# A change to a kernel

A Trainium2 kernel in raw Bass. Each change is traced through the code before it is run; then its result is given, and at the end why.

## The inputs

From the reference program:

~~~python
D_MODEL = 1024
BATCH = 1
SEQ = 512
DEPTH = 1
N_META = 16
EPS = 1e-6
POOL_WINDOWS = (2, 4, 8, 16)
N_POOL_GROUPS = 4
D_POOL = D_MODEL // 2
POOL_GROUP = D_POOL // N_POOL_GROUPS
N_HEADS = 8
D_LAT = D_MODEL // 8
N_IDX_HEADS = 8
D_IDX = 32
INDEX_SCALE = (N_IDX_HEADS ** -0.5) * (D_IDX ** -0.5)
ATTN_SCALE = D_LAT ** -0.5
Q_BLOCK = 128
TOP_K_MAX = 256
D_CONV = D_MODEL // 2
CONV_WIDTH = 3
N_BRANCH = 3
D_FF = -(-8 * D_MODEL // (3 * 256)) * 256
SPLITS = (D_POOL, N_HEADS * D_LAT, D_LAT, N_IDX_HEADS * D_IDX, D_IDX,
          N_IDX_HEADS, D_CONV, D_CONV, D_CONV, N_BRANCH * D_MODEL)
N_IN = sum(SPLITS)
PLE_DIM = 256
HEAD_DIM = 64
FOX_HEADS = 8
SB_HEADS = 8
FOX_WIDTH = FOX_HEADS * HEAD_DIM
SB_WIDTH = SB_HEADS * HEAD_DIM
D_FF_2 = 2816
FORGET_BIAS_INIT = 2.0
IN_SIZES = (FOX_WIDTH, FOX_WIDTH, FOX_WIDTH, FOX_HEADS, SB_WIDTH, SB_WIDTH, SB_WIDTH, D_MODEL, D_MODEL)
IN_WIDTH = 3 * FOX_WIDTH + FOX_HEADS + 3 * SB_WIDTH + 2 * D_MODEL
def setup_inputs(seed=0):
    out = dict(first_inputs(seed))
    for name, value in second_inputs(seed + 1).items():
        if name != "x":
            out[name + "_2"] = value
    return out
def setup_inputs(seed=0):
    import zlib
    import numpy as np
    out = dict(_drawn_inputs(seed))
    spreads = {}
    factors = {'b_gate': 8.0,
     'kv_norm_g': 3.856,
     'ffn1_norm_2': 2.801,
     'forget_bias_2': 45.992,
     'q_norm_2': 8.0,
     'k_norm_2': 8.0,
     'ffn2_norm_2': 3.363,
     'ple_norm_2': 54.576}
    for name, (base, spread) in spreads.items():
        noise = np.random.default_rng([zlib.crc32(name.encode()), seed]).standard_normal(out[name].shape)
        drawn = base * np.exp(spread * noise) if base else spread * noise
        out[name] = __import__('jax').numpy.asarray(drawn.astype(out[name].dtype))
    for name, factor in factors.items():
        out[name] = (out[name] * factor).astype(out[name].dtype)
    return out
~~~

## The kernel

This version passes the check below. Parts that the changes do not touch are left out, as marked.

~~~python
from contextlib import ExitStack
import concourse.bass as bass
from concourse import mybir
F32 = mybir.dt.float32
F32R = mybir.dt.float32r
ACT = mybir.ActivationFunctionType
ALU = mybir.AluOpType
AX = mybir.AxisListType
P = 128
D = 1024
DK = D // P
T = 512
META = 16
# ... lines 14 to 16 left out
QB = T // P
# ... lines 18 to 20 left out
HEADS = 8
# ... lines 22 to 45 left out
STEPS, _n = [], 0
for _third in range(84):
    _k = 1 if 0 < _third <= 40 or 40 < _third < 82 and _third % 3 != 1 else 0
    STEPS.append(range(_n, _n + _k))
# ... lines 50 to 69 left out
def build(nc, I, out):
    with ExitStack() as ctx:
# ... lines 72 to 91 left out
        ident = sb("ident", [P, P])
# ... lines 93 to 151 left out
        edge = at("edge", 15328, [META, 2, META])
# ... lines 153 to 194 left out
        ps = ctx.enter_context(nc.psum_tensor("ps", [P, 8, 512], F32))
# ... lines 196 to 215 left out
        edge_in = sem("edge_in")
# ... lines 217 to 234 left out
        units = ("lg_ready", "mx_done", "exp_done", "p_ready", "pt_ready", "pt_copy_a", "pt_copy_d", "pv_ready", "hi_done", "y_split")
# ... lines 236 to 290 left out
        def _(sp):
            def slot(c, k, w):
                return raw[:, c % 2, 0:k * w].rearrange("p (k n) -> p k n", k=k)
            def load(c, parts, per=0, i=None):
# ... lines 295 to 297 left out
                for dst, src in parts:
                    sp.dma_start(dst, src).then_inc(raw_in[c % 2], 16)
# ... lines 300 to 392 left out
            for j in range(11):
                for third in range(6):
                    for n in STEPS[6 * j + third]:
# ... lines 396 to 400 left out
                    if third == 3:
# ... lines 402 to 431 left out
        def _(pool):
            pool.memset(ident[:], 0.0).then_inc(consts, 1)
# ... lines 434 to 438 left out
            pool.affine_select(out=ident[:], in_=ident[:], compare_op=ALU.not_equal, fill=1.0, base=0, **tri).then_inc(consts, 1)
# ... lines 440 to 536 left out
            def lowered(c, third):
                return (lo_part, 2 * (c - C_SQ - 1) + third) if 0 < third < 3 else (w_lo, c if third == 0 else c + 1)
            B = att["sb"]
            for j in range(14):
                c = C_SQ + j + 1
                for third in range(6):
                    for n in STEPS[6 * j + third]:
# ... lines 544 to 546 left out
                        if h is not None and h < HEADS:
                            stack_low(F, h, qF, kF, qt1, kt1, kt2, *lowered(c, third))
                        elif h is not None:
                            stack_low(B, h - HEADS, qS, kS, sq1, sk1, sk2, *lowered(c, third))
                    if third < 3:
                        low_of_part(c, third)
# ... lines 553 to 559 left out
        def _(pe):
# ... lines 561 to 694 left out
                            cr, k0 = c + 3 * j + r, sum(DOWN_K[:r])
                            pe.wait_ge(w_lo, lin(cr + 1, 6, i))
                            if j == 0:
                                pe.wait_ge(h_split, FK * f + k0 + kn)
                            for t in range(2):
                                if r == 0:
                                    pe.wait_ge(acc_free, lin(2 * (c - 2 + j) + t + 1, 4 * j + 2 * t + 6, i))
                                for k in range(kn):
                                    o = CW * k + P * t
                                    mm = passes(ps[:, bank(c + j, t), :], cr % 2, lambda wt: wt[:, cr % 2, o:o + P],
                                                fh[:, k0 + k, :], fl[:, k0 + k, :], r == 0 and k == 0, r == 2 and k == kn - 1)
                                mm.then_inc(tile_done, 1)
            opening()
            chunk(C_QI, xh, xl, steps=lambda t, k: norm_sums(0, C_QI) if (t, k) == (1, 2) else None)
            def latent_sums():
                pe.wait_ge(consts, 9)
                pe.wait_ge(csq_done, 1)
                for z in range(2):
                    mm = pe.matmul(ps[:, 5 + 2 * z, 0:HALF], ones[:].bitcast(F32), sq[:, HALF * z:HALF * z + HALF], start=True, stop=True)
                mm.then_inc(css_done, 1)
                for q in range(QB):
                    mm = pe.transpose(ps[:, 1, HEADS * q:HEADS * q + HEADS], kw[D_IDX:KW, META + P * q:META + P * q + P],
                                      ident[D_IDX:KW, D_IDX:KW])
                mm.then_inc(wi_turned, 1)
            chunk(C_Q, xh, xl, between=latent_sums)
            def score(n):
                q, h, k0, k1 = SCORES[n]
                if n >= 4:
                    pe.wait_ge(score_acc, n - 3)
                pe.matmul(ps[:, score_bank(n), 0:k1 - k0], qst[:, h, P * q:P * q + P], kst[:, k0:k1],
                          start=True, stop=True).then_inc(s_ready, 1)
            for j in range(3):
                def run(t, k):
                    n = DK * (2 * j + t) + k - SCORE_LEAD
                    if n == 0:
                        pe.wait_ge(qst_dup, 16)
                        pe.wait_ge(qst_lo, 4)
                        pe.wait_ge(ks_dup, 16)
                        pe.wait_ge(ks_lo, 1)
                        pe.wait_ge(wi_done, 1)
                        pe.wait_ge(crt_done, 1)
                    if 0 <= n < len(SCORES):
                        score(n)
                chunk(C_Q + 1 + j, xh, xl, steps=run)
            def turn_latents():
                pe.wait_ge(score_acc, len(SCORES))
                pe.wait_ge(c_done, 1)
                for q in range(QB):
                    pe.transpose(ps[:, 5, P * q:P * q + P], cT[:, P * q:P * q + P], ident[:])
                pe.transpose(ps[0:META, 7, 0:P], cT[:, T:TM], ident[:]).then_inc(c_turned, 1)
            pe.wait_ge(score_acc, len(SCORES) - 2)
            chunk(C_U, xh, xl, full=(True, True), between=turn_latents)
            pe.wait_ge(ctok_done, 2)
            for c in range(C_U + 1, C_CB):
                chunk(c, xh, xl, full=(True, True))
            chunk(C_CB, xh, xl)
            def mix_pools():
                pe.wait_ge(misc_in, 32)
                pe.wait_ge(acc_free, 2 * C_CB)
                for g in range(4):
                    pe.wait_ge(pooled_done, g + 1)
                    pe.matmul(ps[:, 2 * g + 1, :], pwt[:, g, :], pooled[:, g, :], start=True, stop=True).then_inc(mix_done, 1)
            chunk(C_CB + 1, xh, xl, between=mix_pools)
            with pe.Fori(0, 2) as i:
                for q in range(2):
                    c = C_AC + 3 * q
                    chunk(c, xh, xl, 6, i)
                    chunk(c + 1, xh, xl, 6, i)
                    if q == 0:
                        pe.wait_ge(a_split, 4)
                        pe.wait_ge(co_split, 4)
                    pair(c + 2, ah, al, coh, col_, 6, i)
            def attention(A, read, scores, key_tiles, value_piece, bank_left, extra=0):
                def qk(n):
                    if n >= 2:
                        pe.wait_ge(A[read], n - 1)
                    scores(n).then_inc(A["lg_ready"], 1)
                def step(n):
                    if n + 2 < QB * HEADS:
                        qk(n + 2)
# ... lines 775 to 785 stand in the diff
                    if n < QB * HEADS:
                        pe.wait_ge(A["p_ready"], n + 1)
                        key_tiles(n, q).then_inc(A["pt_ready"], 1)
                return qk, step
            A = att["dsa"]
            def dsa_scores(n):
                h, q = divmod(n, QB)
                b, qs_ = 1 + 2 * (n % 2), slice(P * q, P * q + P)
                if not split_scores(n):
                    for z, cs in enumerate(score_parts(n)):
                        mm = pe.matmul(ps[:, b + z, 0:cs.stop - cs.start], qT[:, h, qs_], cT[:, cs], start=True, stop=True)
                    return mm
                pe.wait_ge(q_split, h)
                for z, cs in enumerate(score_parts(n)):
                    o = ps[:, b + z, 0:cs.stop - cs.start]
                    pe.matmul(o, qh[:, h, qs_], cTh[:, cs], start=True, stop=False)
                    pe.matmul(o, qh[:, h, qs_], cTl[:, cs], start=False, stop=False)
                    mm = pe.matmul(o, ath[:, h, qs_], cTh[:, cs], start=False, stop=True)
                return mm
            def dsa_turn(n, q):
# ... lines 806 to 812 stand in the diff
                mm = pe.matmul(o[:, first:T], ctok[:, q, :], pT[:, q, first:T], start=q == 0, stop=False)
                if q == QB - 1:
                    mm = pe.matmul(o[:, seen_from(QB):T], ctok[:, QB, :], pT[:, QB, seen_from(QB):T], start=False, stop=True)
                return mm
            def dsa_split(h):
                if h >= 1:
                    pe.wait_ge(A["y_split"], h)
            pe.wait_ge(ct_split, 1)
            qk, step = attention(A, "mx_done", dsa_scores, dsa_turn, dsa_piece, dsa_split, extra=1)
            pe.wait_ge(acc_free, 2 * (C_GB - 1))
            qk(0)
            qk(1)
            for j in range(4):
                def run(t, k):
                    n = DSA_STEPS.get(2 * DK * j + DK * t + k)
                    if n == 0:
                        pe.wait_ge(acc_free, 2 * C_GB)
                    if n is not None:
                        step(n)
                chunk(C_GB + j, xh, xl, steps=run)
            pe.wait_ge(acc_free, 2 * C_WB - 1)
            with pe.Fori(0, 2) as i:
                for j in range(2):
                    chunk(C_WB + j, ath, atl, 2, i, ready=(att["dsa"]["y_split"], 0),
                          between=None if j else lambda: pe.wait_ge(acc_free, 2 * C_WB))
            with pe.Fori(0, 2) as i:
                for j in range(2):
                    chunk(C_O + j, mh, ml, 2, i, ready=(m_split, 0))
            ffn(0, 1, 1)
            ffn(1, 2, 2)
            chunk(C_FQ, xh, xl, X=3, steps=lambda t, k: norm_sums(3, C_FQ) if (t, k) == SUMS_AT else None)
            def head_sums(n):
                pe.wait_ge(hq_lo, n + 1)
                if n >= 2:
                    pe.wait_ge(hq_rt, n - 1)
                o = ps[:, 5 + 2 * (n % 2), :]
                pe.matmul(o, onesblk[:], hqh[:, n % 2, :], start=True, stop=False)
                pe.matmul(o, onesblk[:], hql[:, n % 2, :], start=False, stop=True).then_inc(hq_ss, 1)
            chunk(C_FQ + 1, xh, xl)
            pe.wait_ge(rs_done, 4)
            for q in range(QB):
                mm = pe.transpose(ps[:, 1, P * q:P * q + P], rs[:, META + P * q:META + P * q + P], ident[:])
            mm.then_inc(rtok_turned, 1)
            head_sums(0)
            head_sums(1)
            def tokens(c, steps=None):
                s = c % 2
                pe.wait_ge(w_lo, c + 1)
                for t in range(2):
                    pe.wait_ge(acc_free, 2 * (c - (1 if c >= C_SQ else 2)) + t + 1)
                    for z in range(2):
                        q = 2 * t + z
                        if c == C_FV and q == 1:
                            pe.wait_ge(rtok_done, 1)
                        o = ps[:, bank(c, t) + z, 0:FW] if c == C_FV else value_tile(c, t, z)
                        for k in range(DK):
                            th, tl = (x[:, k, META + P * q:META + P * q + P] for x in (xh, xl))
                            if c == C_FV:
                                ch, clo = (wt[:, FW * k:FW * k + FW] for wt in (whi_v, wlo_v))
                            else:
                                ch, clo = (wt[:, s, CW * k:CW * k + CW] for wt in (whi, wlo))
                            pe.matmul(o, th, ch, start=k == 0, stop=False)
                            pe.matmul(o, th, clo, start=False, stop=False)
                            mm = pe.matmul(o, tl, ch, start=False, stop=k == DK - 1)
                            if z and k == DK - 1:
                                mm.then_inc(tile_done, 1)
                            if steps and (z, k) in ((0, 4), (1, 2), (1, DK - 1)):
                                steps(t, THIRDS[((0, 4), (1, 2), (1, DK - 1)).index((z, k))])
            def turn_forget():
                pe.wait_ge(ftok_done, QB)
                for q in range(QB):
                    mm = pe.transpose(ps[0:HEADS, 1, P * q:P * q + P], ftok[:, q, :], ident[:])
                mm.then_inc(f_turned, 1)
            tokens(C_FV)
            head_sums(2)
            head_sums(3)
            chunk(C_FK, xh, xl, between=turn_forget)
            chunk(C_FK + 1, xh, xl)
            head_sums(4)
            head_sums(5)
# ... lines 893 to 922 left out
            def value_piece(h, j):
                o, v = ps[:, out_bank(h), P * j:T], values_of(h)
                if j == 0:
                    pe.wait_ge(F["pt_copy_a"], QB * (h + 1))
                    pe.wait_ge(F["pt_copy_d"], QB * (h + 1))
# ... lines 928 to 931 left out
            def second_step(n):
# ... lines 933 to 935 left out
                if n < SCORED:
                    if n >= 2:
                        pe.wait_ge(F["pt_copy_a"], n - 1)
                        pe.wait_ge(F["pt_copy_d"], n - 1)
                    pe.wait_ge(F["p_ready"], n + 1)
                    for j in range(q + 1):
                        mm = pe.transpose(ps[:, turn_bank(n), P * j:P * j + P], pu[:, n % UNITS, P * j:P * j + P], ident[:])
# ... lines 943 to 950 left out
            for j in range(14):
                c = C_SQ + j
                def run(t, k):
                    if k in THIRDS:
                        for n in STEPS[6 * j + 3 * t + THIRDS.index(k)]:
# ... lines 956 to 985 left out
        def _(act):
# ... lines 987 to 1164 left out
            def probabilities(A, n, src, dst):
                act.wait_ge(A["mx_done"], n + 1)
                act.activation(dst, src, ACT.Exp, bias=nmx[:, n:n + 1], scale=-1.0,
# ... lines 1168 to 1275 left out
            act.wait_ge(act_seq, 1)
            act.activation(ft[:], ft[:], ACT.Exp, scale=-1.0).then_inc(act_seq, 1)
            act.wait_ge(act_seq, 2)
            act.activation(ft[:], ft[:], ACT.Ln, bias=ones[0:HEADS, 0:1].bitcast(F32)).then_inc(ft_done, 1)
            act.wait_ge(f_done, 1)
            act.activation(fFs[:], fF[:], ACT.Copy).then_inc(f_hi, 1)
            act.wait_ge(consts, 16)
            for z in range(2):
                act.activation(kt2[z][far(z).start:far(z).start + HEADS, :], fF[:], ACT.Copy).then_inc(f_rows, 1)
            def stack_high(A, h, q, k, q1, k1, read=None):
                z, r = h % 2, near(h)
                if read is not None:
                    act.wait_ge(att["fox"]["lg_ready"], read)
                act.wait_ge(hq_out, 5 + h // 2)
                act.activation(q1[z][r, :], q[r, h // 2, :], ACT.Copy).then_inc(A["st_hi"], 1)
                act.activation(k1[z][r, :], k[r, h // 2, :], ACT.Copy).then_inc(A["st_hi"], 1)
            F = att["fox"]
            high(C_SQ)
            head_square(6, C_FK + 1)
            head_square(7, C_FK + 1)
            head_root(4)
            head_root(5)
            stack_high(F, 0, qF, kF, qt1, kt1)
            stack_high(F, 1, qF, kF, qt1, kt1)
            values_high(C_FV1, 0, vF, 0)
            head_root(6)
            head_root(7)
            values_high(C_FV1, 1, vF, 0)
            def high_part(c, part):
                k0, k1 = part_rows(part)
                if part == 0:
                    act.wait_ge(raw_in[c % 2], raw_level(c, 0, None))
                    act.wait_ge(tile_done, 2 * (c - 1))
                act.activation(whi[:, c % 2, CW * k0:CW * k1], raw[:, c % 2, CW * k0:CW * k1],
                               ACT.Copy).then_inc(hi_part if part < 2 else w_hi, 1)
            def fox_unit(n):
                masked = pu[:, n % UNITS, 0:P * (n % QB + 1)]
                probabilities(F, n, masked, masked)
            def stick_unit(n):
                w = P * (n % QB + 1)
                z = ps[:, 2 * (n % 2) + 1, 0:w]
                act.wait_ge(F["pt_ready"], n - UNITS + 1)
                if n < QB * HEADS + UNITS:
                    act.activation(pu[:, n % UNITS, w - 1:w], zone[:, P:P + 1], ACT.Copy)
                act.wait_ge(F["lg_ready"], n + 1)
                act.activation(pu[:, n % UNITS, 0:w - 1], z[:, 0:w - 1], ACT.Sigmoid).then_inc(beta_done, 1)
                act.wait_ge(beta_done, n - QB * HEADS + 1)
                act.activation(z, z, ACT.Sigmoid, scale=-1.0).then_inc(F["exp_done"], 1)
            def pair_high(i):
                act.wait_ge(F["y_sum"], 2 * i + 2)
                act.activation(outputs_of(i)[0], ysum, ACT.Copy).then_inc(F["hi_done"], 1)
            def second_step(n):
                h, q = divmod(n, QB)
                if n < SCORED:
                    copy_turned(F, n, turn_bank(n), fpTh, 1)
                if n + 2 < QB * HEADS:
                    fox_unit(n + 2)
                    if n + 3 == QB * HEADS:
                        act.preload_act_table_set("sigmoid_and_others")
                elif n + 2 < SCORED:
                    stick_unit(n + 2)
                if n % (2 * QB) == QB and n > QB:
                    pair_high(n // (2 * QB) - 1)
                if q == QB - 1 and h >= 1:
                    act.wait_ge(F["pv_ready"], QB * h)
                    if h >= 2:
                        act.wait_ge(F["y_sum"], h - 1)
                    act.activation(yhalf[0:HEAD_DIM, :], ps[HEAD_DIM:P, out_bank(h - 1), :], ACT.Copy).then_inc(F["o_half"], 1)
                s = stacked_at(n)
                if s is not None and s < HEADS:
                    stack_high(F, s, qF, kF, qt1, kt1, QB * (s - 1))
                elif s is not None:
                    if s == HEADS:
                        act.wait_ge(acc_free, 2 * C_SV)
                        act.wait_ge(f_lo, 2)
                        act.wait_ge(F["st_dup1"], 48 * HEADS // 2)
                    stack_high(B, s - HEADS, qS, kS, sq1, sk1, QB * (s - 1))
            fox_unit(0)
            fox_unit(1)
            B = att["sb"]
            for j in range(14):
                c = C_SQ + j
                for third in range(6):
                    for n in STEPS[6 * j + third]:
                        second_step(n)
                    if C_SV <= c < C_GF and third % 3 == 2:
                        values_high(c, third // 3, vS[c - C_SV], 0)
                    if third < 3:
                        high_part(c + 1, third)
            pair_high(7)
            high(C_MX + 1)
            act.wait_ge(acc_free, 2 * C_MX)
            with act.Fori(0, 2) as i:
                for q in range(2):
                    for kind in range(2):
                        for t in range(2):
                            g = one(gates, lin(DK * kind + 2 * q + t, 4, i))
                            act.activation(g, g, ACT.Sigmoid).then_inc(sig_done, 1)
                    merged(m2h, 2 * q + 1, 0, one(gates, lin(2 * q, 4, i)), 2 * DK, 4, i)
                    merged(m2h, 2 * q + 2, 1, one(gates, lin(2 * q + 1, 4, i)), 2 * DK, 4, i)
                    high(C_MX + q + 2, 2, i)
            project(C_O2, 4, V_F2)
            ffn(2, 4, V_PL)
            root(5)
            for j in range(4):
                c = C_PG + j
                if c + 2 < N_CHUNKS:
                    high(c + 2)
                for t in range(2):
                    act.wait_ge(acc_free, 2 * c + t + 1)
                    act.activation(sg[:, 2 * j + t, :], sg[:, 2 * j + t, :], ACT.Sigmoid).then_inc(sig_done, 1)
                if j == 1:
                    for k in range(2):
                        act.wait_ge(p_in, 16)
                        act.activation(pTh[:, k, :], ptT[:, k, :], ACT.Copy).then_inc(ph_done, 1)
        @block.vector
        def _(dve):
            steps = [0]
            def link(ins):
                ins.then_inc(dve_seq, 1)
                steps[0] += 1
                dve.wait_ge(dve_seq, steps[0])
            def stt(o, a, s, b, op0, op1):
                return dve.scalar_tensor_tensor(o, a, s, b, op0, op1)
            def clear(S):
                if S:
                    dve.wait_ge(ss_done, S)
                dve.memset(ssum[:], 0.0).then_inc(ssum_done, 1)
            def split(X, n, gain, per=0, i=None, lo=META):
                nn = lin(n, per, i)
                dve.wait_ge(xh_done, lin(DK * X + n + 1, per, i))
                stt(one(xl, nn)[:, lo:TM], one(hT, nn)[:, lo:TM], col(vec, lin(gain + n, per, i)),
                    one(xh, nn)[:, lo:TM].bitcast(F32), ALU.mult, ALU.subtract).then_inc(x_split, 1)
            def add_square(S, n, per=0, i=None, lo=META):
                dve.wait_ge(sq_done, lin(DK * S + n + 1, per, i))
                dve.wait_ge(ssum_done, lin(9 * S + 1 + n, per, i))
                dve.tensor_tensor(ssum[:, lo:TM], ssum[:, lo:TM], sq[:, lo:TM], ALU.add).then_inc(ssum_done, 1)
            def feed(S, n, gain, per=0, i=None):
                split(S, n, gain, per, i)
                add_square(S, n, per, i)
                if S == 2:
                    dve.wait_ge(sq2_done, lin(n + 1, per, i))
                    dve.wait_ge(ssum2_done, lin(n + 1, per, i))
                    dve.tensor_tensor(ssum2, ssum2, sq2, ALU.add).then_inc(ssum2_done, 1)
            def root(S):
                dve.wait_ge(rt_done, S + 1)
                dve.reciprocal(rsx, rt[:, META:TM]).then_inc(rs_done, 1)
                dve.wait_ge(rs_done, S + 1)
            def split_sums(S):
                r = ssum[:, META:TM]
                link(dve.tensor_copy(ssh[:], r))
                dve.tensor_tensor(ssl[:], r, ssh[:].bitcast(F32), ALU.subtract).then_inc(sum_split, 1)
            def closing_root():
                r = ssum[:, META:TM]
                dve.wait_ge(rt_done, 3)
                link(dve.reciprocal(r, rt[:, META:TM]))
                link(dve.tensor_tensor(ssum2, r, r, ALU.mult))
                dve.tensor_tensor(ssum2, ssum2, ps[:, bank(C_F[1] + 1, 1) + 1, :], ALU.mult).then_inc(ms2_done, 1)
                dve.wait_ge(rt2_done, 1)
                link(dve.reciprocal(rsx, rt[:, META:TM]))
                dve.tensor_tensor(rsx, rsx, r, ALU.mult).then_inc(rs_done, 1)
                dve.wait_ge(rs_done, 3)
            rsx = rs[:, META:TM]
            rs2 = rs[:].rearrange("p (z t) -> p z t", z=2)
            def done(c, t, per=0, i=None):
                dve.wait_ge(tile_done, lin(2 * c + t + 1, 2 * per, i))
            def scaled(o, c, t, per=0, i=None):
                done(c, t, per, i)
                dve.tensor_tensor(o, ps[0:o.shape[0], bank(c, t), :], rsx[0:o.shape[0]], ALU.mult).then_inc(acc_free, 1)
            def scaled_full(o, c, t):
                done(c, t)
# ... lines 1447 to 1601 left out
                for t in range(2):
                    scaled_full(u[:, 2 * j + t, :], C_U + j, t)
                some_search(5)
                dve.wait_ge(acc_free, 2 * (C_U + j) + 2)
                pool_group(2 * j)
                pool_group(2 * j + 1)
            dve.wait_ge(pooled_done, 4)
            for j in range(2):
                for t in range(2):
                    scaled_full(cc[:, 2 * j + t, :], C_CC + j, t)
                some_search(7)
            for j in range(2):
                for t in range(2):
                    scaled_full(cv[t], C_CU + j, t)
                for t in range(2):
                    g = 2 * j + t
                    dve.wait_ge(acc_free, 2 * (C_CU + j) + t + 1)
                    link(dve.tensor_tensor(cv[t], cv[t], cc[:, g, :], ALU.mult))
                    link(dve.tensor_scalar(cy[:, g, :], cv[t][:, META - 2:TM - 2], vec[:, V_CW + g:V_CW + g + 1], None, ALU.mult))
                    for r in (1, 2):
                        w = V_CW + 4 * r + g
                        link(stt(cy[:, g, :], cv[t][:, META - 2 + r:TM - 2 + r], vec[:, w:w + 1], cy[:, g, :], ALU.mult, ALU.add))
                some_search(5 - 3 * j)
            def gated_conv(c):
                for t in range(2):
                    g = 2 * (c - C_CB) + t
                    if g:
                        dve.wait_ge(co_split, g)
                    scaled(co[:], c, t)
                    dve.wait_ge(acc_free, 2 * c + t + 1)
                    dve.tensor_tensor(co[:], co[:], cy[:, g, :], ALU.mult).then_inc(co_done, 1)
                    dve.wait_ge(coh_done, g + 1)
                    dve.wait_ge(co_done, g + 1)
                    dve.tensor_tensor(col_[:, g, :], co[:], coh[:, g, :].bitcast(F32), ALU.subtract).then_inc(co_split, 1)
            gated_conv(C_CB)
            for g in range(4):
                dve.wait_ge(ah_done, g + 1)
                stt(al[:, g, :], ps[:, 2 * g + 1, :], vec[:, V_PS + g:V_PS + g + 1], ah[:, g, :].bitcast(F32),
                    ALU.mult, ALU.subtract).then_inc(a_split, 1)
            gated_conv(C_CB + 1)
            dve.wait_ge(co_split, 4)
            dve.wait_ge(ct_hi, 1)
            dve.tensor_tensor(cTl[:], cT[:], cTh[:].bitcast(F32), ALU.subtract).then_inc(ct_split, 1)
            for i in range(2):
                for q in range(2):
                    c = C_AC + 3 * q
                    for kind in range(2):
                        for t in range(2):
                            scaled(tmp[:, 2 * kind + t, :], c + kind, t, 6, i)
                        some_search(4)
                    for t in range(2):
                        done(c + 2, t, 6, i)
                        b = bank(c + 2, t)
                        dve.wait_ge(sig_done, lin(4 * q + 2 + t + 1, 8, i))
                        dve.tensor_tensor(tmp[:, t, :], tmp[:, t, :], ps[:, b, :], ALU.mult).then_inc(mul_done, 1)
                        dve.tensor_tensor(tmp[:, 2 + t, :], tmp[:, 2 + t, :], ps[:, b + 1, :], ALU.mult).then_inc(acc_free, 1)
                        dve.wait_ge(mul_done, lin(2 * q + t + 1, 4, i))
                        dve.wait_ge(acc_free, lin(2 * (c + 2) + t + 1, 12, i))
                        dve.tensor_tensor(one(msum, lin(2 * q + t, 4, i)), tmp[:, t, :], tmp[:, 2 + t, :], ALU.add).then_inc(m_done, 1)
                    dve.wait_ge(m_done, lin(2 * q + 2, 4, i))
                    some_search(4)
            some_search(1000)
            def normalise(A, n, probs):
                dve.wait_ge(A["exp_done"], n + 1)
                link(dve.reciprocal(rden[:, n:n + 1], den[:, n:n + 1]))
                dve.tensor_scalar(probs, probs, rden[:, n:n + 1], None, ALU.mult).then_inc(A["p_ready"], 1)
            A = att["dsa"]
            def dsa_unit(n):
                w, b = META + P * (n % QB + 1), 1 + 2 * (n % 2)
                halves = lambda x: x
                logits = ps[:, b:b + 2, :].rearrange("p b k -> p (b k)")[:, 0:w]
                if split_scores(n) and w > 512:
                    halves = lambda x: x.rearrange("p (z k) -> p z k", z=2)
                    logits = ps[:, b:b + 2, 0:HALF]
                dve.wait_ge(A["lg_ready"], n + 1)
                if n >= 2:
                    dve.wait_ge(A["exp_done"], n - 1)
                dve.tensor_tensor_reduce(halves(lm[:, n % 2, 0:w]), logits, halves(sc[:, n % QB, 0:w]), -1.0, 3.0e38, ALU.add, ALU.min,
                                         nmx[:, n:n + 1]).then_inc(A["mx_done"], 1)
            def dsa_edge(n):
# ... lines 1682 to 1688 stand in the diff
                if h >= 1:
                    dve.wait_ge(A["pv_ready"], min(n - QB + 2, QB * h))
                c = seen_from(q + 1)
                dve.tensor_copy(pT[0:META, q + 1, c:c + META], edge[:, n % 2, :]).then_inc(edge_in, 1)
            def query_low(h):
                dve.wait_ge(q_hi, h)
                dve.tensor_tensor(ath[:, h, P:T], qT[:, h, P:T], qh[:, h, P:T].bitcast(F32), ALU.subtract).then_inc(q_split, 1)
            dsa_unit(0)
            dsa_unit(1)
            for n in range(2):
                normalise(A, n, pr[:, n % 2, 0:META + P * (n % QB + 1)])
            for j in range(1, QB + 1):
                link(dve.memset(pT[:, j, seen_from(j):P * j], 0.0))
            query_low(1)
            for slot in range(4 * 2 * DK):
                if slot % DK == DK - 1:
                    scaled(gb[:, slot // DK, :], C_GB + slot // (2 * DK), slot // DK % 2)
                n = DSA_STEPS.get(slot)
                if n is None:
                    continue
                if n + 2 < QB * HEADS:
                    dsa_unit(n + 2)
                if n % QB == QB - 1 and n >= QB:
                    h = n // QB - 1
                    dve.wait_ge(A["hi_done"], h + 1)
                    dve.tensor_tensor(atl[:, h, :], ps[:, 7, :], ath[:, h, :].bitcast(F32),
                                      ALU.subtract).then_inc(A["y_split"], 1)
                if 1 <= n <= QB * HEADS:
                    dsa_edge_in(n - 1)
                if n < QB * HEADS:
                    dsa_edge(n)
                if n % QB == 1 and (n + 7) // QB < HEADS:
                    query_low((n + 7) // QB)
                if n + 2 < QB * HEADS:
                    normalise(A, n + 2, pr[:, n % 2, 0:META + P * ((n + 2) % QB + 1)])
            def merged(lo_part, hi_part, buf, n, m0, per, i):
                nn = lin(n, per, i)
                dve.wait_ge(mh_done, lin(m0 + n + 1, per, i))
                dve.tensor_tensor(one(lo_part, nn), buf, one(hi_part, nn).bitcast(F32), ALU.subtract).then_inc(m_split, 1)
            with dve.Fori(0, 2) as i:
                for n in range(4):
                    c, t = C_WB + n // 2, n % 2
                    g = one(gb, lin(n, 4, i))
                    done(c, t, 2, i)
                    dve.wait_ge(sig_done, lin(16 + n + 1, 4, i))
                    dve.tensor_tensor(g, g, ps[:, bank(c, t), :], ALU.mult).then_inc(acc_free, 1)
                    dve.wait_ge(acc_free, lin(2 * c + t + 1, 4, i))
                    dve.tensor_tensor(g, g, one(msum, lin(n, 4, i)), ALU.add).then_inc(m_done, 1)
                    dve.wait_ge(m_done, lin(DK + n + 1, 4, i))
                    merged(ml, mh, g, n, 0, 4, i)
            project(C_O, 1, V_N2)
            ffn(0, 1, 1.0, V_FP)
            ffn(1, 2, 0.5, V_MX)
            root(3)
            def head_scaled(n, c):
                if n >= 4:
                    dve.wait_ge(hq_out, n - 3)
                scaled(qs[:, n % 4, :], c, n % 2)
            def head_normed(n):
                dst, g = (qF, V_QN) if n < 4 else (kF, V_KN)
                dve.wait_ge(hq_rt, n + 1)
                r = rtq[:, n % 4, :]
                if n < 4:
                    link(dve.tensor_scalar(r, r, -(HEAD_DIM ** -0.5), None, ALU.mult))
                stt(dst[:, n % 4, :], qs[:, n % 4, :], vec[:, g:g + 1], r, ALU.mult, ALU.mult).then_inc(hq_out, 1)
            def head_low(n):
                dve.wait_ge(hq_hi, n + 1)
                dve.tensor_tensor(hql[:, n % 2, :], rtq[:, n % 4, :], hqh[:, n % 2, :].bitcast(F32), ALU.subtract).then_inc(hq_lo, 1)
            def values_low(c, t, v, j, level):
                dve.wait_ge(v_hi, level)
                for z in range(2):
                    q = 2 * t + z
                    if c == C_FV:
                        dve.tensor_scalar(ftok[:, q, :], ps[:, bank(c, t) + z, CW:FW], rtok[:, q:q + 1], None, ALU.mult).then_inc(ftok_done, 1)
                    ins = stt(v[:, q, j:j + 4, HEAD_DIM:P], value_tile(c, t, z).rearrange("p (h d) -> p h d", h=4),
                              rtok[:, q:q + 1], v[:, q, j:j + 4, 0:HEAD_DIM].bitcast(F32), ALU.mult, ALU.subtract)
                ins.then_inc(acc_free, 1)
            head_scaled(0, C_FQ)
            head_scaled(1, C_FQ)
            head_low(0)
            head_low(1)
            dve.wait_ge(rtok_turned, 1)
            dve.tensor_copy(rtok[:], ps[:, 1, :].rearrange("p (q t) -> p q t", q=QB)[:, :, 0]).then_inc(rtok_done, 1)
            head_scaled(2, C_FQ + 1)
            head_scaled(3, C_FQ + 1)
            head_normed(0)
            head_normed(1)
            head_low(2)
            head_low(3)
            dve.wait_ge(rtok_done, 1)
            for t in range(2):
                values_low(C_FV, t, vF, 4, t + 1)
            head_normed(2)
            head_normed(3)
            head_scaled(4, C_FK)
            dve.wait_ge(f_turned, 1)
            dve.wait_ge(misc_in, 32)
            dve.tensor_scalar(fz[:], ps[0:HEADS, 1, :], fbias[:, 0:1], None, ALU.add).then_inc(fz_done, 1)
            head_scaled(5, C_FK)
            head_low(4)
            head_low(5)
            dve.wait_ge(ft_done, 1)
            dve.wait_ge(fz_done, 1)
            link(stt(fz[:], fz[:], 0.0, ft[:], ALU.min, ALU.subtract))
            dve.wait_ge(consts, 12)
            dve.tensor_tensor_scan(fF[:], fz[:], fz[:], 0.0, ALU.add, ALU.bypass).then_inc(f_done, 1)
            dve.wait_ge(f_done, 1)
            dve.wait_ge(f_hi, 1)
            for z in range(2):
                r = far(z).start + 32
                dve.tensor_tensor(kt2[z][r:r + HEADS, :], fF[:], fFs[:].bitcast(F32), ALU.subtract).then_inc(f_lo, 1)
            head_scaled(6, C_FK + 1)
            head_scaled(7, C_FK + 1)
            head_low(6)
            head_low(7)
            head_normed(4)
            head_normed(5)
            values_low(C_FV1, 0, vF, 0, 3)
# ... lines 1807 to 1819 left out
            def fox_low(n):
# ... lines 1821 to 1823 left out
                dve.tensor_tensor(lo, ps[:, turn_bank(n), 0:P * (q + 1)].rearrange("p (j t) -> p j t", j=q + 1), hi.bitcast(F32),
                                  ALU.subtract).then_inc(F["pt_copy_d"], 1)
# ... lines 1826 to 1858 left out
            for j in range(14):
                c = C_SQ + j
                for third in range(6):
                    if third % 3 == 2 and c < C_SV:
                        sb_projection(c, third // 3)
                    if third % 3 == 2 and c >= C_GF:
                        scaled(gates[:, 2 * (c - C_GF) + third // 3, :], c, third // 3)
                    for n in STEPS[6 * j + third]:
                        second_step(n)
                    if third % 3 == 2 and C_SV <= c < C_GF:
                        values_low(c, third // 3, vS[c - C_SV], 0, 5 + 2 * (c - C_SV) + third // 3)
# ... lines 1870 to 1933 left out
~~~

## The check

Each version is built for the chip and then run in the instruction-level simulator with its race detector on. The run must end, and the outputs must be finite and agree with the reference within bounds. A version can fail by a data race, a semaphore race, a deadlock, NaN or inf, wrong values, a read of memory that it has not written, or a refusal by the build. The simulator fills memory that was never written with NaN and refuses most reads of bytes that still belong to an earlier tile. The race detector takes semaphore waits and drains, with what follows from them, as order. Queue order serves between TensorE's matmuls and transposes, except in the row-tile case below; on another engine it does not order a compute instruction's write after an earlier compute instruction's read, whatever the distance. It also counts as data races, when nothing orders them, two engines on one PSUM bank and 32-partition quadrant, reads included; two matmuls from different row tiles of one tiling mode into one bank and quadrant; and two Pool instructions in which different Q7 cores both read or both write the same 16 partitions, the cores being counted from each operand's start partition. A wait on an engine's compute instruction covers its earlier compute instructions. Most reads of SBUF or PSUM bytes last written under another tensor's name are refused, padding included.

## Change 1, to the kernel above

~~~diff
--- before.py
+++ after.py
@@ -775,11 +775,11 @@
                     h, q = divmod(n, QB)
                     if 1 <= n <= QB * HEADS:
                         pe.wait_ge(A["pt_copy_a"], n)
+                    if extra and 2 <= n < QB * HEADS:
+                        pe.wait_ge(A["pt_copy_d"], n - 1)
+                    if h >= 1:
                         if extra:
-                            pe.wait_ge(A["pt_copy_d"], n)
-                    if extra and n >= 2:
-                        pe.wait_ge(edge_in, min(n - 1, QB * HEADS))
-                    if h >= 1:
+                            pe.wait_ge(edge_in, n - QB + 1)
                         if q == 0:
                             bank_left(h - 1)
                         value_piece(h - 1, q).then_inc(A["pv_ready"], 1)
@@ -806,7 +806,7 @@
                 src = pr[:, n % 2]
                 for j in range(q + 1):
                     pe.transpose(ps[:, 5, P * j:P * j + P], src[:, P * j:P * j + P], ident[:])
-                return pe.transpose(ps[0:META, 6, 0:P], src[:, P * (q + 1):P * (q + 1) + META], ident[:])
+                return pe.transpose(ps[0:META, 6, P * (n % 2):P * (n % 2) + P], src[:, P * (q + 1):P * (q + 1) + META], ident[:])
             def dsa_piece(h, q):
                 o = ps[:, 7, :]
                 first = seen_from(q)
@@ -1682,7 +1682,7 @@
                 dve.wait_ge(A["pt_ready"], n + 1)
                 if n >= 2:
                     dve.wait_ge(edge_in, n - 1)
-                dve.tensor_copy(edge[:, n % 2, :], ps[0:META, 6, P - META:P]).then_inc(A["pt_copy_d"], 1)
+                dve.tensor_copy(edge[:, n % 2, :], ps[0:META, 6, P * (n % 2) + P - META:P * (n % 2) + P]).then_inc(A["pt_copy_d"], 1)
             def dsa_edge_in(n):
                 h, q = divmod(n, QB)
                 dve.wait_ge(A["pt_copy_d"], n + 1)
~~~

### Trace

1. The hunks, in order.
 - `attention.step`: the wait `pt_copy_d >= n` (under `extra`, 1 <= n <= 32) becomes `pt_copy_d >= n - 1` for 2 <= n < 32. The wait `edge_in >= min(n - 1, 32)` becomes `edge_in >= n - QB + 1`, only with h >= 1.
 - `dsa_turn`: the 16-row edge transpose goes to `ps[0:16, 6, 128*(n%2) : +128]` instead of columns 0:128.
 - `dsa_edge`: VectorE reads `ps[0:16, 6, 128*(n%2)+112 : 128*(n%2)+128]` instead of 112:128.

2. Bounds and operands. For even n the transpose fills columns 0..127 and the read takes 112..127. For odd n they are 128..255 and 240..255. Both lie within the 512 fp32 of bank 6, TensorE writes PSUM and VectorE may read it. Each read matches its transpose's columns. Legal.

3. Does a value piece still see its edge data? `dsa_edge_in(m)`, with m = 4h'+q', writes `pT[0:16, q'+1, ...]`. At step n = 4h+q, `value_piece(h-1, q)` reads `pT[:, q]`, whose edge came from unit n-5, so `edge_in` must be n-4. For q = 3 it also reads `pT[:, 4]`, from unit n-4, so n-3 is needed.
 - The new wait gives n-3 for every q: at n=4 it is 1, at n=7 it is 4, at n=19 it is 16, at n=35 it is 32. The first needs are 0 at n=4 and 4 at n=7.
 - The read is covered, and 32 equals the total number of edge increments.

4. May an edge write overtake an older value read? Before writing unit m with h >= 1, VectorE executes `dve.wait_ge(A["pv_ready"], min(n - QB + 2, QB * h))`. For m=4 it waits for 2, pieces 0 and 1 of head 0; block 1 is what it overwrites. For m=7 it waits min(5,4)=4, all pieces of head 0. That closes the pT write after read.

5. Is there a new cycle? At VectorE step n, `dsa_edge_in(n-1)` wants at most `pv_ready` n-3, which TensorE gives in its step n. TensorE step n needs `edge_in` n-3 and `pt_copy_d` n-1, both from VectorE steps before n. The changed waits ask for earlier counts than the old ones, so they add no cycle.

6. Do the two column halves protect bank 6? Transpose n reuses the half last used by n-2. `pt_copy_d >= n - 1` says that edge copies 0..n-2 finished, so the bytes are safe. At n=0 and n=1 the halves are used first. Yet copy n-1 reads the same bank and partitions 0..15, quadrant 0, while transpose n writes there. The Trainium skill's PSUM page says that collisions are by bank and quadrant, disjoint columns included, and that the hardware does not arbitrate.

7. Does another wait order copy n-1 before transpose n? Take n=1. TensorE step 1 first calls `qk(3)`, which waits `mx_done >= 2`: VectorE issues `dsa_unit(1)` before the slot loop, ahead of `dsa_edge(0)`. Then comes `pt_copy_a >= 1`, ScalarE's copy of unit 0. The new `pt_copy_d` wait needs n >= 2 and h is 0, so neither applies. Then `p_ready >= 2`, from `normalise(A, 1, ...)`, also before the slot loop. None of these VectorE events follows `dsa_edge(0)`.

8. A middle trip, n=10. `mx_done >= 11` is unit 10, issued in VectorE step 8. `pt_copy_d >= 9` is edge copy 8. `edge_in >= 7` is older. `p_ready >= 11` is the normalise in VectorE step 8. Edge copy 9 sits in VectorE step 9, after all of these. The last trip n=31 is the same: `pt_copy_d >= 30` covers copy 29 (index 29), while copy 30 is open.

9. Could ScalarE carry the order through `pt_copy_a >= n`? Its copy loop for this attention is left out. Its visible Exp wait is `mx_done >= n + 1`; for unit n+1 that comes from `dsa_unit(n+1)`, which stands before `dsa_edge_in` and `dsa_edge(n-1)` in VectorE step n-1. The printed lines show no wait by which ScalarE would learn of the edge copy. `chunk` waits are left out too; the printed `acc_free` increments come once per eight slots and cannot cover each unit.

10. The other direction: `dsa_edge(n-1)` waits only `pt_ready >= n`, met by transpose n-1, so VectorE may be reading when TensorE starts transpose n. Nothing orders the two either way. Before the change `pt_copy_d >= n` was exactly this order.

11. Weighing. The pT data, bounds and counts hold. The unordered pair `dsa_edge(n-1)` read against `dsa_turn(n)` write, on bank 6 quadrant 0, arises from n=1 and recurs through the attention. The forecast is a data race reported as a PSUM bank conflict, ahead of any value error; the remaining doubt is the omitted ScalarE lines.

Verdict before the run: it fails with a data race (chance of passing: 4 in 100).

### Result

The version failed with a data race.

~~~text
PsumBankConflict: PSUM bank conflict (core 0): PE WRITE(ps) and the earlier DVE READ(ps) both use PSUM bank 6, partitions 0-31, and nothing orders them: the earlier instruction is DVE instruction #343 and engine PE is only synchronized with DVE instructions through #335.
Prior Instruction I-11669 : DVE TensorCopy wait:S[dsa_pt_ready]>=1 out=[dt.float32@edge_86_set:[[32, 16], [1, 16]]] in=[dt.float32@ps_set+3184:[[4096, 16], [1, 16]]]  update:S[dsa_pt_copy_d]++1
Current Instruction I-3240 :  PE Matmult out=[dt.float32@ps_set+3200:[[4096, 16], [1, 128]]] in=[dt.float32@ident_set:[[128, 128], [1, 128]], dt.float32@pr_88_set+784:[[1056, 128], [1, 16]]] start_tensor_calc=True stop_tensor_calc=True is_transpose=True tile_size=(128, 32) tile_position=(0, 0)  update:S[dsa_pt_ready]++1
  F
~~~

## Trying a fix

Steps 6, 7 and 11 found it: PE I-3240 is odd `dsa_turn(1)`, writing at ps+3200; DVE #343 is `dsa_edge(0)`, reading at +3184, both in bank 6, partitions 0-31. Alternate transposes need different quadrants, since column halves do not separate the engines.

~~~diff
--- before.py
+++ after.py
@@ -807,5 +807,5 @@
                 for j in range(q + 1):
                     pe.transpose(ps[:, 5, P * j:P * j + P], src[:, P * j:P * j + P], ident[:])
-                return pe.transpose(ps[0:META, 6, P * (n % 2):P * (n % 2) + P], src[:, P * (q + 1):P * (q + 1) + META], ident[:])
+                return pe.transpose(ps[32 * (n % 2):32 * (n % 2) + META, 6, 0:P], src[:, P * (q + 1):P * (q + 1) + META], ident[:])
             def dsa_piece(h, q):
                 o = ps[:, 7, :]
@@ -1683,5 +1683,5 @@
                 if n >= 2:
                     dve.wait_ge(edge_in, n - 1)
-                dve.tensor_copy(edge[:, n % 2, :], ps[0:META, 6, P * (n % 2) + P - META:P * (n % 2) + P]).then_inc(A["pt_copy_d"], 1)
+                dve.tensor_copy(edge[:, n % 2, :], ps[32 * (n % 2):32 * (n % 2) + META, 6, P - META:P]).then_inc(A["pt_copy_d"], 1)
             def dsa_edge_in(n):
                 h, q = divmod(n, QB)
~~~

Copy n-1 and transpose n now use different quadrants of bank 6. Reuse of a quadrant by n and n-2 is ordered by `pt_copy_d >= n - 1`. Both reads match their writes, and `edge` stays on partitions 0..15. The new risks are the column tile at partition 32, which the build must derive from the output, and earlier users of quadrant 1, whose waits are partly left out. Printed full-partition reads suggest that these are already ordered, so a pass is likely. Chance of passing: 86 in 100.

The patched version was refused by the build.

~~~text
DOES NOT COMPILE: (Matmult: I-3240)Source Kernel "kernel:"File "kernel.py",line 809 [INTERNAL_ERROR] [NCC_IBIR151] PSUM partition on transpose matrix multiplication outputs must be 0, got partition 32 instead!
[cut]
~~~

### A second try, on top of the first

The first try named the right fault, but its patch fell short: the build refused it before any run. The message puts Matmult I-3240, line 809, at output partition 32, while this transpose must write its PSUM output from partition 0. That is `dsa_turn(1)`, where `32 * (n % 2)` is 32. Every edge transpose therefore stays in quadrant 0 of bank 6, and the bank conflict with `dsa_edge(n - 1)` needs real order. A repair has to supply `pt_copy_d >= n` before transpose n. Its place is directly before the 16-row transpose: the bank-5 transposes and `value_piece` do not touch bank 6 and keep their relaxed waits. The column halves return on both engines; the loosened `edge_in` wait stays. Another bank is no choice, since scores take 1, 3 and 4, turns 5 and outputs 7, and `chunk` likely takes 0 and 2.

~~~diff
--- before.py
+++ after.py
@@ -807,5 +807,7 @@
                 for j in range(q + 1):
                     pe.transpose(ps[:, 5, P * j:P * j + P], src[:, P * j:P * j + P], ident[:])
-                return pe.transpose(ps[32 * (n % 2):32 * (n % 2) + META, 6, 0:P], src[:, P * (q + 1):P * (q + 1) + META], ident[:])
+                if n >= 1:
+                    pe.wait_ge(A["pt_copy_d"], n)
+                return pe.transpose(ps[0:META, 6, P * (n % 2):P * (n % 2) + P], src[:, P * (q + 1):P * (q + 1) + META], ident[:])
             def dsa_piece(h, q):
                 o = ps[:, 7, :]
@@ -1683,5 +1685,5 @@
                 if n >= 2:
                     dve.wait_ge(edge_in, n - 1)
-                dve.tensor_copy(edge[:, n % 2, :], ps[32 * (n % 2):32 * (n % 2) + META, 6, P - META:P]).then_inc(A["pt_copy_d"], 1)
+                dve.tensor_copy(edge[:, n % 2, :], ps[0:META, 6, P * (n % 2) + P - META:P * (n % 2) + P]).then_inc(A["pt_copy_d"], 1)
             def dsa_edge_in(n):
                 h, q = divmod(n, QB)
~~~

Count n means that copies 0 to n-1 have finished, so none reads bank 6 while transpose n writes; copy n follows through `pt_ready >= n + 1`. Copy n-1 needs only `pt_ready >= n` and older events, all given before TensorE step n reaches this wait, so no cycle appears. The remaining risk is a left-out user that relied on the old wait at the start of the step or on its last count at n=32; the `edge_in` wait reaches 32 at n=35, which makes that risk small. Chance of passing: 93 in 100.

The patched version passed the check.

The run confirms that the returned wait cures the bank conflict; the patched version was not run on a chip. "Alternate transposes need different quadrants" is too strong: order within one quadrant suffices. The patch gives up overlapping edge transpose n with copy n-1. The column halves and the earlier `pt_copy_d >= n - 1` wait are now redundant, though no run tested them alone. "`chunk` likely takes 0" was a guess at left-out lines.

## Why change 1 failed

The Trainium skill's PSUM page gives the deciding rule: two engines collide by bank and quadrant, disjoint columns included. Before the change `pe.wait_ge(A["pt_copy_d"], n)` supplied the order. On a chip an overlap of the TensorE write and the VectorE read would raise `PSUM_COLLISION`, and the edge copy could return wrong data. The first try met a different rule, the build's: a float32 transpose like this one must write PSUM from partition 0. This kernel on a chip: not run.

The trace in hindsight. Steps 6 and 7 decided it. Three slips had no effect on the finding. Step 3 says that the edge of `pT[:, q]` "came from unit n-5"; at q = 0 there is none, since `dsa_edge_in` writes only blocks 1 to 4, so the count n-4 is needed only from q = 1 on. Step 10 says that `dsa_edge(n-1)` "waits only `pt_ready >= n`"; for n >= 3 it also waits `edge_in >= n - 2`, which VectorE itself increments and which adds no order against transpose n. Step 5 says that the changed waits "ask for earlier counts than the old ones"; at n=35 the old and the new `edge_in` counts are both 32. Step 9 rested partly on left-out ScalarE and `chunk` lines; the first result settles that they add no order at n=1. Step 4 and the conclusion of step 3 hold: the patched version keeps the relaxed `edge_in` wait and passes.

To carry over. When a PSUM tile is double-buffered by columns and its wait is relaxed by one unit, check whether both halves sit in one bank and quadrant. If they do, the other engine's latest read must still be ordered before the next write. That wait can stand directly before the write, and a float32 transpose like this one cannot move to another quadrant's output partitions to avoid it.
